# Kernel tail: residual and row statistics of the last column block done in two halves, and the final output stores spread over two queues

A Trainium2 kernel in Tile, reviewed for correctness before it was run.

## The reference

~~~python
import jax, jax.numpy as jnp
from jax import lax
import numpy as np
D_MODEL = 2048
BATCH = 1
SEQ = 512
DEPTH = 1
D_MIX = D_MODEL
RWKV_HEAD_DIM = 64
RWKV_WIDTH = D_MODEL // 2
RWKV_HEADS = RWKV_WIDTH // RWKV_HEAD_DIM
RWKV_DECAY_RANK = 64
RWKV_ICLR_RANK = 64
RWKV_GN_EPS = 64e-5
MOBA_HEAD_DIM = 128
MOBA_WIDTH = D_MODEL // 4
MOBA_HEADS = MOBA_WIDTH // MOBA_HEAD_DIM
MOBA_BLOCK = 256
MOBA_TOPK = 3
MOBA_Q_CHUNK = 16
GLA_WIDTH = D_MODEL // 4
GLA_KEY_WIDTH = GLA_WIDTH // 2
GLA_HEADS = 4
GLA_KEY_DIM = GLA_KEY_WIDTH // GLA_HEADS
GLA_VALUE_DIM = GLA_WIDTH // GLA_HEADS
GLA_GATE_RANK = 16
GLA_GATE_TEMP = 16.0
GLA_CHUNK = 64
NORM_EPS = 1e-6
RWKV_SHIFT_SIZES = (RWKV_WIDTH, RWKV_WIDTH, RWKV_WIDTH, RWKV_DECAY_RANK, RWKV_ICLR_RANK)
RWKV_SHIFT_COLS = 3 * RWKV_WIDTH + RWKV_DECAY_RANK + RWKV_ICLR_RANK
IN_SIZES = (RWKV_SHIFT_COLS, RWKV_WIDTH,
            MOBA_WIDTH, MOBA_WIDTH, MOBA_WIDTH, MOBA_WIDTH,
            GLA_KEY_WIDTH, GLA_KEY_WIDTH, GLA_WIDTH, GLA_WIDTH, GLA_GATE_RANK)
D_IN = RWKV_SHIFT_COLS + RWKV_WIDTH + 4 * MOBA_WIDTH + 2 * GLA_KEY_WIDTH + 2 * GLA_WIDTH + GLA_GATE_RANK
kernel_name = 'hybrid_rwkv7_moba_gla_parallel_heads'
def _split(t, sizes):
    offsets = np.cumsum(np.array(sizes))[:-1].tolist()
    return jnp.split(t, offsets, axis=-1)
def _rmsnorm(x, w):
    xf = x.astype(jnp.float32)
    y = xf * lax.rsqrt(jnp.mean(xf * xf, axis=-1, keepdims=True) + NORM_EPS)
    return (y * w.astype(jnp.float32)).astype(x.dtype)
def _rwkv7_mix(p_shift, g, mu, w0, w2, a0, a2, k_k, k_a, r_k, ln_w, ln_b):
    B, S, _ = p_shift.shape
    H, N = RWKV_HEADS, RWKV_HEAD_DIM
    p = p_shift.astype(jnp.float32)
    prev = jnp.pad(p, ((0, 0), (1, 0), (0, 0)))[:, :-1]
    p = p + mu * (prev - p)
    r, k, v, wd, ad = _split(p, RWKV_SHIFT_SIZES)
    w = w0 + jnp.tanh(wd) @ w2
    w = -jax.nn.softplus(-w) - 0.5
    decay = jnp.exp(-jnp.exp(w))
    a = jax.nn.sigmoid(a0 + ad @ a2)
    r, k, v, decay, a = (t.reshape(B, S, H, N) for t in (r, k, v, decay, a))
    kk = k * k_k.reshape(H, N)
    kk = kk * lax.rsqrt(jnp.maximum(jnp.sum(kk * kk, axis=-1, keepdims=True), 1e-24))
    k = k * (1.0 + (a - 1.0) * k_a.reshape(H, N))
    a_vec = -kk
    b_vec = kk * a
    def step(state, inp):
        r_t, w_t, k_t, v_t, a_t, b_t = inp
        sa = jnp.einsum('bhvk,bhk->bhv', state, a_t)
        state = (state * w_t[:, :, None, :] + sa[..., None] * b_t[:, :, None, :]
                 + v_t[..., None] * k_t[:, :, None, :])
        return state, jnp.einsum('bhvk,bhk->bhv', state, r_t)
    xs = (jnp.moveaxis(r, 1, 0), jnp.moveaxis(decay, 1, 0), jnp.moveaxis(k, 1, 0),
          jnp.moveaxis(v, 1, 0), jnp.moveaxis(a_vec, 1, 0), jnp.moveaxis(b_vec, 1, 0))
    _, y = lax.scan(step, jnp.zeros((B, H, N, N), jnp.float32), xs)
    y = jnp.moveaxis(y, 0, 1)
    mean = jnp.mean(y, axis=-1, keepdims=True)
    var = jnp.mean(jnp.square(y - mean), axis=-1, keepdims=True)
    y = (y - mean) * lax.rsqrt(var + RWKV_GN_EPS) * ln_w.reshape(H, N) + ln_b.reshape(H, N)
    y = y + jnp.sum(r * k * r_k, axis=-1, keepdims=True) * v
    return y.reshape(B, S, RWKV_WIDTH) * jax.nn.silu(g.astype(jnp.float32))
def _moba_mix(q, k, v, g):
    B, S, _ = q.shape
    H, D = MOBA_HEADS, MOBA_HEAD_DIM
    n_blocks = -(-S // MOBA_BLOCK)
    s_pad = n_blocks * MOBA_BLOCK
    def heads(t):
        t = t.astype(jnp.float32).reshape(B, S, H, D).transpose(0, 2, 1, 3)
        return jnp.pad(t, ((0, 0), (0, 0), (0, s_pad - S), (0, 0)))
    qh, kh, vh = heads(q), heads(k), heads(v)
    kb = kh.reshape(B, H, n_blocks, MOBA_BLOCK, D)
    vb = vh.reshape(B, H, n_blocks, MOBA_BLOCK, D)
    k_mean = jnp.mean(kb, axis=3)
    q_block = jnp.arange(s_pad) // MOBA_BLOCK
    past = jnp.arange(n_blocks)[None, :] < q_block[:, None]
    gate = jnp.where(past, jnp.einsum('bhsd,bhnd->bhsn', qh, k_mean), -jnp.inf)
    topk = min(MOBA_TOPK, n_blocks)
    _, sel = lax.top_k(gate, topk)
    sel_valid = sel < q_block[None, None, :, None]
    scale = D ** -0.5
    bi = jnp.arange(B)[:, None, None, None]
    hi = jnp.arange(H)[None, :, None, None]
    def chunk(i):
        start = i * MOBA_Q_CHUNK
        q_c = lax.dynamic_slice_in_dim(qh, start, MOBA_Q_CHUNK, axis=2)
        sel_c = lax.dynamic_slice_in_dim(sel, start, MOBA_Q_CHUNK, axis=2)
        val_c = lax.dynamic_slice_in_dim(sel_valid, start, MOBA_Q_CHUNK, axis=2)
        blk = start // MOBA_BLOCK
        k_own = lax.dynamic_slice_in_dim(kh, blk * MOBA_BLOCK, MOBA_BLOCK, axis=2)
        v_own = lax.dynamic_slice_in_dim(vh, blk * MOBA_BLOCK, MOBA_BLOCK, axis=2)
        k_sel = kb[bi, hi, sel_c]
        v_sel = vb[bi, hi, sel_c]
        s_sel = jnp.einsum('bhqd,bhqnjd->bhqnj', q_c, k_sel) * scale
        s_sel = jnp.where(val_c[..., None], s_sel, -jnp.inf)
        s_sel = s_sel.reshape(B, H, MOBA_Q_CHUNK, topk * MOBA_BLOCK)
        q_pos = start + jnp.arange(MOBA_Q_CHUNK)
        k_pos = blk * MOBA_BLOCK + jnp.arange(MOBA_BLOCK)
        s_own = jnp.einsum('bhqd,bhjd->bhqj', q_c, k_own) * scale
        s_own = jnp.where(k_pos[None, :] <= q_pos[:, None], s_own, -jnp.inf)
        p = jax.nn.softmax(jnp.concatenate([s_sel, s_own], axis=-1), axis=-1)
        p_sel = p[..., :topk * MOBA_BLOCK].reshape(B, H, MOBA_Q_CHUNK, topk, MOBA_BLOCK)
        p_own = p[..., topk * MOBA_BLOCK:]
        return (jnp.einsum('bhqnj,bhqnjd->bhqd', p_sel, v_sel)
                + jnp.einsum('bhqj,bhjd->bhqd', p_own, v_own))
    o = lax.map(chunk, jnp.arange(s_pad // MOBA_Q_CHUNK))
    o = o.transpose(1, 2, 0, 3, 4).reshape(B, H, s_pad, D)[:, :, :S]
    o = o.transpose(0, 2, 1, 3).reshape(B, S, MOBA_WIDTH)
    return o * jax.nn.silu(g.astype(jnp.float32))
def _gla_mix(q, k, v, g, gate_low, a_up, a_b, norm_w):
    B, S, _ = q.shape
    H, DK, DV, C = GLA_HEADS, GLA_KEY_DIM, GLA_VALUE_DIM, GLA_CHUNK
    n = S // C
    log_a = jax.nn.log_sigmoid(gate_low.astype(jnp.float32) @ a_up + a_b) / GLA_GATE_TEMP
    def chunks(t, d):
        return t.astype(jnp.float32).reshape(B, n, C, H, d).transpose(0, 3, 1, 2, 4)
    qc = chunks(q, DK) * (DK ** -0.5)
    kc, vc, la = chunks(k, DK), chunks(v, DV), chunks(log_a, DK)
    b = jnp.cumsum(la, axis=3)
    b_last = b[:, :, :, -1:, :]
    qe = qc * jnp.exp(b)
    ke = kc * jnp.exp(-b)
    kd = kc * jnp.exp(b_last - b)
    causal = jnp.tril(jnp.ones((C, C), dtype=bool))
    att = jnp.where(causal, jnp.einsum('bhncd,bhnjd->bhncj', qe, ke), 0.0)
    o_intra = jnp.einsum('bhncj,bhnje->bhnce', att, vc)
    ds = jnp.einsum('bhncd,bhnce->bhnde', kd, vc)
    dec = jnp.exp(b_last[:, :, :, 0, :])
    def step(state, inp):
        ds_n, dec_n = inp
        return dec_n[..., None] * state + ds_n, state
    _, s_prev = lax.scan(step, jnp.zeros((B, H, DK, DV), jnp.float32),
                         (jnp.moveaxis(ds, 2, 0), jnp.moveaxis(dec, 2, 0)))
    s_prev = jnp.moveaxis(s_prev, 0, 2)
    o = o_intra + jnp.einsum('bhncd,bhnde->bhnce', qe, s_prev)
    o = o.transpose(0, 2, 3, 1, 4).reshape(B, S, H, DV)
    o = o * lax.rsqrt(jnp.mean(o * o, axis=-1, keepdims=True) + NORM_EPS) * norm_w
    return o.reshape(B, S, GLA_WIDTH) * jax.nn.silu(g.astype(jnp.float32))
def setup_inputs(seed: int = 0) -> dict:
    key = jax.random.key(seed)
    ks = jax.random.split(key, 20)
    f32 = jnp.float32
    nrm = lambda k_, shape, s: jax.random.normal(k_, shape, f32) * s
    return {
        'x': nrm(ks[0], (BATCH, SEQ, D_MODEL), 1.0),
        'norm_w': 1.0 + nrm(ks[1], (DEPTH, D_MODEL), 0.02),
        'w_in': nrm(ks[2], (DEPTH, D_MODEL, D_IN), D_MODEL ** -0.5),
        'w_out': nrm(ks[3], (DEPTH, D_MIX, D_MODEL), 0.5 * D_MIX ** -0.5),
        'rwkv_mu': jax.random.uniform(ks[4], (DEPTH, RWKV_SHIFT_COLS), f32),
        'rwkv_w0': jax.random.uniform(ks[5], (DEPTH, RWKV_WIDTH), f32, -4.0, 0.0),
        'rwkv_w2': nrm(ks[6], (DEPTH, RWKV_DECAY_RANK, RWKV_WIDTH), 0.1),
        'rwkv_a0': nrm(ks[7], (DEPTH, RWKV_WIDTH), 0.1),
        'rwkv_a2': nrm(ks[8], (DEPTH, RWKV_ICLR_RANK, RWKV_WIDTH), RWKV_ICLR_RANK ** -0.5),
        'rwkv_k_k': 0.85 + nrm(ks[9], (DEPTH, RWKV_WIDTH), 0.05),
        'rwkv_k_a': 1.0 + nrm(ks[10], (DEPTH, RWKV_WIDTH), 0.05),
        'rwkv_r_k': nrm(ks[11], (DEPTH, RWKV_HEADS, RWKV_HEAD_DIM), 0.1),
        'rwkv_ln_w': 1.0 + nrm(ks[12], (DEPTH, RWKV_WIDTH), 0.02),
        'rwkv_ln_b': nrm(ks[13], (DEPTH, RWKV_WIDTH), 0.02),
        'gla_a_up': nrm(ks[14], (DEPTH, GLA_GATE_RANK, GLA_KEY_WIDTH), GLA_GATE_RANK ** -0.5),
        'gla_a_b': nrm(ks[15], (DEPTH, GLA_KEY_WIDTH), 0.1),
        'gla_norm_w': 1.0 + nrm(ks[16], (DEPTH, GLA_VALUE_DIM), 0.02),
        'final_norm_w': 1.0 + nrm(ks[17], (D_MODEL,), 0.02),
    }
def reference(x, norm_w, w_in, w_out, rwkv_mu, rwkv_w0, rwkv_w2, rwkv_a0, rwkv_a2,
              rwkv_k_k, rwkv_k_a, rwkv_r_k, rwkv_ln_w, rwkv_ln_b,
              gla_a_up, gla_a_b, gla_norm_w, final_norm_w):
    for l in range(DEPTH):
        h = _rmsnorm(x, norm_w[l])
        p = h @ w_in[l]
        (p_rwkv, g_a, q_b, k_b, v_b, g_b,
         q_c, k_c, v_c, g_c, low_c) = _split(p, IN_SIZES)
        y_a = _rwkv7_mix(p_rwkv, g_a, rwkv_mu[l], rwkv_w0[l], rwkv_w2[l], rwkv_a0[l], rwkv_a2[l],
                         rwkv_k_k[l], rwkv_k_a[l], rwkv_r_k[l], rwkv_ln_w[l], rwkv_ln_b[l])
        y_b = _moba_mix(q_b, k_b, v_b, g_b)
        y_c = _gla_mix(q_c, k_c, v_c, g_c, low_c, gla_a_up[l], gla_a_b[l], gla_norm_w[l])
        mix = jnp.concatenate([y_a, y_b, y_c], axis=-1).astype(x.dtype)
        x = x + mix @ w_out[l]
    return _rmsnorm(x, final_norm_w)
_first_inputs = setup_inputs
def setup_inputs(seed=0):
    import zlib
    import numpy as np
    out = dict(_first_inputs(seed))
    spreads = {}
    factors = {'norm_w': 5.067,
     'rwkv_w2': 11.854,
     'rwkv_a0': 6.64,
     'rwkv_k_k': 64.0,
     'rwkv_k_a': 5.195,
     'rwkv_ln_w': 64.0,
     'rwkv_ln_b': 64.0,
     'gla_a_up': 3.779,
     'gla_a_b': 64.0,
     'gla_norm_w': 64.0,
     'final_norm_w': 7.967,
     'rwkv_w0': 3.238}
    for name, (base, spread) in spreads.items():
        noise = np.random.default_rng([zlib.crc32(name.encode()), seed]).standard_normal(out[name].shape)
        drawn = base * np.exp(spread * noise) if base else spread * noise
        out[name] = __import__('jax').numpy.asarray(drawn.astype(out[name].dtype))
    for name, factor in factors.items():
        out[name] = (out[name] * factor).astype(out[name].dtype)
    return out
_narrow_inputs = setup_inputs
def setup_inputs(seed=0):
    out = dict(_narrow_inputs(seed))
    wider = {'rwkv_k_k': 7.42,
     'rwkv_ln_w': 8.3,
     'rwkv_ln_b': 7.8,
     'gla_norm_w': 11.16,
     'final_norm_w': 3.17}
    for name, times in wider.items():
        mean = out[name].mean()
        out[name] = (mean + times * (out[name] - mean)).astype(out[name].dtype)
    return out
_drawn_inputs = setup_inputs
def setup_inputs(seed=0):
    import zlib
    import numpy as np
    out = dict(_drawn_inputs(seed))
    spreads = {}
    factors = {}
    for name, (base, spread) in spreads.items():
        noise = np.random.default_rng([zlib.crc32(name.encode()), seed]).standard_normal(out[name].shape)
        drawn = base * np.exp(spread * noise) if base else spread * noise
        out[name] = __import__('jax').numpy.asarray(drawn.astype(out[name].dtype))
    for name, factor in factors.items():
        out[name] = (out[name] * factor).astype(out[name].dtype)
    return out
~~~

## The kernel before

This version passed the check below.

Parts that the change does not touch are left out, as marked.

~~~python
import math
from contextlib import ExitStack
import numpy as np
import concourse.bass as bass
import concourse.tile as tile
from concourse import mybir
from concourse._compat import with_exitstack
F32 = mybir.dt.float32
F32R = mybir.dt.float32r
I32 = mybir.dt.int32
AF = mybir.ActivationFunctionType
ALU = mybir.AluOpType
AX = mybir.AxisListType
S, D = 512, 2048
KT = D // 128
C = 64
NC = S // C
DECAY = math.exp(-0.5)
SHIFT = 3200
NORM_EPS = 1e-6
GN_EPS = 64e-5
C_R, C_K, C_V, C_WD, C_GA = 0, 1024, 2048, 3072, 3200
C_QB, C_KB, C_VB, C_GB = 4224, 4736, 5248, 5760
C_QC, C_KC, C_VC, C_GC, C_LOW = 6272, 6528, 6784, 7296, 7808
P_NW, P_MU, P_W0, P_A0, P_KK, P_KA, P_RK, P_LW, P_LB, P_GB, P_GN = 0, 16, 41, 49, 57, 65, 73, 81, 89, 97, 99
NPAR = 100
K_ID, K_MI, K_MS, K_CM, K_BD, K_HS = 0, 128, 192, 256, 384, 512
NCST = 514
ORDER = """wdad k0 ga0 k1 r0 ga1 r1 v0 gq0 low v1 gk0 gv0 gg0 k2 gv1 k3 r2 gg1 ga2 r3 gk1 gq1 gg2 v2 gv2 ga3 v3 gv3 k5 k4 mg0 gg3 r4 r5 v4 mk0 mq0 ga4 ga5 v5 k6 mv0 mq1 mk1 mg1 r6 k7 mv1 r7 v6 mq2 ga6 mk2 mv2 v7 mg2 mk3 mq3 mv3 mg3 ga7"""
FIRST = {"wdad": C_WD, "low": C_LOW, "k": C_K, "r": C_R, "v": C_V, "ga": C_GA, "gq": C_QC, "gk": C_KC, "gv": C_VC,
# ... lines 31 to 34 left out
JOBS = [(n, first_column(n)) for n in ORDER.split()]
K_ORDER = [0, 1, 12, 13, 2, 3, 14, 15, 8, 9, 4, 5, 10, 6, 7, 11]
N_FIRST = 3
NGB = 4
SKEW = (0, 5, 12, 30)
MARGIN, BACKLOG, PATIENCE = 0.1, 3.5, 4.0
TABLES = {AF.Exp: "exp", AF.Sigmoid: "sig", AF.Tanh: "sig", AF.Silu: "silu", AF.Sqrt: "sqrt", AF.Ln: "ln"}
class Clock:
# ... lines 43 to 47 left out
    def pe(self, cost, tiling):
        old, self.tiling = self.tiling, tiling
        if old != tiling:
            whole = (old in "rf") + (tiling in "rf")
            cost += 0.1 + 0.1 * (whole == 1) - 0.1 * (old == "r" and tiling == "f")
        return self.add("pe", cost)
    def add(self, eng, cost, dep=0.0):
        c = self.cur
        if c is not None:
            dep = max(dep, c.start, c.end + (0.2 if c.eng != eng else 0.13 if eng != "pe" else 0.0))
        end = self.t[eng] = max(self.t[eng], dep) + cost
        if c is not None:
# ... lines 60 to 70 left out
def tile_hybrid(ctx: ExitStack, tc: tile.TileContext, x, xT, wu, wlow, wout, par, cst, w2a2_d, aup_d, fw, out):
    nc = tc.nc
    ck = Clock()
    pool = ctx.enter_context(tc.tile_pool(name="main", bufs=1))
    psum = ctx.enter_context(tc.tile_pool(name="psum", bufs=1, space=bass.MemoryType.PSUM))
    dram = ctx.enter_context(tc.tile_pool(name="dram", bufs=1, space=bass.MemoryType.DRAM))
    ctx.enter_context(tc.manual_schedule())
    def sb(name, shape, dt=F32, tag=None):
        t_ = pool.tile(list(shape), dt, name=name, tag=tag or name)
# ... lines 80 to 85 left out
    def mm(o, l, r, start=True, stop=True, skip=False):
        m, n = numel(l), numel(r)
        rows, cols = (min(q for q in (32, 64, 128) if q >= v) for v in (l.shape[0], m))
        if rows == cols == 128:
            ck.pe(2 * max(0.105, n / 1200 + 0.0025), "f")
        else:
            ck.pe(2 * (n / 2400 + 0.0025), f"{rows}x{cols}")
        nc.tensor.matmul(o, l, r, start=start, stop=stop, skip_group_check=skip)
    def mmr(o, l, r, start, stop):
# ... lines 95 to 100 left out
    def dcost(*aps):
        ps = any(a.space == bass.MemoryType.PSUM for a in aps if hasattr(a, "space"))
        return ((120 if ps else 60) + numel(aps[0])) / 960
    def tt(o, a, b, op, dep=0.0):
        end = ck.add("dve", dcost(o, a, b), dep)
        nc.vector.tensor_tensor(o, a, b, op=op)
        return end
    def stt(o, a, s, b, op0, op1, accum=None, dep=0.0):
        end = ck.add("dve", dcost(o, a, b), dep)
        if accum is None:
            nc.vector.scalar_tensor_tensor(o, a, s, b, op0=op0, op1=op1)
        else:
            nc.vector.scalar_tensor_tensor(o, a, s, b, op0=op0, op1=op1, accum_out=accum)
        return end
    def ts(o, a, s1, s2, op0, op1=None):
        ck.add("dve", dcost(o, a) / 1.6)
        if op1 is None:
            nc.vector.tensor_scalar(o, a, s1, None, op0=op0)
        else:
            nc.vector.tensor_scalar(o, a, s1, s2, op0=op0, op1=op1)
    def vcopy(o, a):
        ck.add("dve", dcost(o, a) / 1.6)
        nc.vector.tensor_copy(o, a)
    def red(o, a, op=ALU.add):
        ck.add("dve", dcost(a, o))
        nc.vector.tensor_reduce(o, a, axis=AX.X, op=op)
    def act(o, a, f, bias=None, scale=None, accum=None, dep=0.0):
        t = TABLES.get(f)
        cost = 0.1 + numel(a) * 0.00084 + 0.1 * ((bias is not None) + (scale is not None))
        if t is not None and t != ck.table:
            ck.table = t
            cost += 1.3
# ... lines 133 to 136 left out
        if scale is not None:
            kw["scale"] = scale
        if accum is not None:
            kw["accum_out"] = accum
        nc.scalar.activation(o, a, f, **kw)
        return end
    def dma(o, i, lands=2.3):
        if ck.cur is not None:
            t = ck.t["dma"] = max(ck.t["dma"], ck.cur.start, ck.cur.end) + 0.45
            ck.cur.ready = max(ck.cur.ready, t + lands)
        nc.sync.dma_start(o, i)
    hT = [(sb(f"hhi{k}", [128, S], F32R), sb(f"hlo{k}", [128, S], F32R)) for k in range(KT)]
    NRAW, NHL = 3, 4
# ... lines 150 to 163 left out
    AW = sb("AW", [128, NC, 2, 3, C])
    BK = sb("BK", [128, NC, 2, 2, C])
    BKt = sb("BKt", [128, NC, 2, 128])
    VS = sb("VS", [128, NC, 2, 2, C])
    ARB = sb("ARB", [128, NC, 2, 2, C])
# ... lines 169 to 189 left out
    NR = sq2[0:64].rearrange("p (i t) -> p i t", i=32)
# ... lines 191 to 203 left out
    consts = sb("consts", [128, NCST])
    pbuf = [sb(f"pbuf{i}", [128, S + 1]) for i in range(2)]
    sel = sb("sel", [128, 130], F32R)
    blockd, hsel = sel[:, 0:128], sel[:, 128:130]
# ... lines 208 to 211 left out
    PC = sb("PC", [128, NC, 2])
# ... lines 213 to 223 left out
    gb = [psum.tile([128, 512], F32, name=f"gb{i}") for i in range(NGB)]
    sbk = [psum.tile([128, 512], F32, name=f"sb{i}") for i in range(8 - NGB)]
    free_banks, bank_free = list(range(8 - NGB)), [0.0] * (8 - NGB)
    Ld = dram.tile([128, 2, NC, C], F32, name="Ld")
    Nd = dram.tile([4, S], F32, name="Nd")
    lowd = dram.tile([32, S], F32, name="lowd")
    Td = dram.tile([64, 32, 32], F32, name="Td")
    Xd = dram.tile([32, 32, 32], F32, name="Xd")
    mixd = [dram.tile([128, S], F32, name=f"mix{k}") for k in range(KT)]
    mix_ready = [False] * KT
    projected_all, direct = [False], set()
    def mixed(k, u):
        if projected_all[0]:
# ... lines 237 to 239 left out
            direct.add(k)
        else:
            dma(mixd[k], u)
        mix_ready[k] = True
    sides = []
    jobs = {n: Job(n) for n, _ in JOBS}
    def runnable(s):
        if s.done or s.cond is not None and not s.cond():
            return False
        s.ready = max([s.ready] + [flag_at.get(n, 0.0) for n in getattr(s.cond, "flags", ())])
# ... lines 250 to 260 left out
    def pump():
        for s in 2 * list(sides):
            now = ck.t["pe"]
            if runnable(s) and s.ready + MARGIN <= now and ck.t["dve"] < now + BACKLOG and ck.t["act"] < now + BACKLOG:
                resume(s)
        sides[:] = [s for s in sides if not s.done]
# ... lines 267 to 280 left out
    def bank(n=1, tiling=None, patience=PATIENCE):
        if tiling is not None and ck.tiling != tiling:
            limit = ck.t["pe"] + patience
            yield lambda: ck.tiling == tiling or forcing[0] or ck.t["pe"] > limit
# ... lines 285 to 292 left out
        if ck.cur.start + MARGIN > ck.t["pe"]:
            yield None
        return got[0] if n == 1 else got
    def release(i):
        bank_free[i] = ck.cur.ready
        free_banks.append(i)
    def projected(name):
# ... lines 300 to 302 left out
        return j
    def evac(name, dst, rows=128):
        yield flag("rstd")
        j = yield from projected(name)
        ck.cur.start = max(ck.cur.start, j.end)
        j.free_at = tt(dst, j.bank[:rows], rstd_b[:rows], ALU.mult)
        j.free = True
        yield None
# ... lines 311 to 320 left out
    def after(n, q):
        return None if q < 0 else flag(f"{n}{q}")
    def rsqrt(v, r, scale, e):
        ts(v, v, scale, e, ALU.mult, ALU.add)
        n = numel(v)
        ck.add("pool", 0.6 + 0.17 * n)
        nc.gpsimd.tensor_tensor(r, v, mhalf[:, 0:n], op=ALU.pow)
        yield None
    def stats():
# ... lines 330 to 342 left out
        flags["rstd"] = True
    def shift_mix(p, m, dst, rows=slice(0, 128)):
        act(dst[rows], p[rows, 1:S + 1], AF.Copy, scale=omu[rows, m:m + 1])
        yield None
        stt(dst[rows], p[rows, 0:S], params[rows, P_MU + m:P_MU + m + 1], dst[rows], ALU.mult, ALU.add)
        yield None
    def start_track():
        yield flag("rstd")
        yield from evac("wdad", pbuf[0][:, 1:S + 1])
        yield from shift_mix(pbuf[0], 24, s1)
        act(s1[0:64], s1[0:64], AF.Tanh)
        act(wd[0:64], s1[0:64], AF.Copy)
# ... lines 355 to 396 left out
    def pair_k(q, j):
# ... lines 398 to 401 left out
        kx = s3[j]
        yield from shift_mix(pbuf[j], 8 + pr, kx)
        act(s4, kx, AF.Copy, scale=col(P_KK, pr))
        act(s5, kx, AF.Square, scale=col(P_KK, pr))
        spawn(f"norms{pr}", key_norms(q, j))
        tt(s1, s2, s0, ALU.mult)
        yield None
        tt(BK[0:64, :, j, 0, :], c3(s4)[0:64], c3(s1)[0:64], ALU.mult)
        tt(BK[64:128, :, j, 1, :], c3(s4)[64:128], c3(s1)[64:128], ALU.mult)
        ts(s2, s2, col(P_KA, pr), oka[:, pr:pr + 1], ALU.mult, ALU.add)
        yield None
        tt(kx, kx, s2, ALU.mult)
# ... lines 414 to 422 left out
    def take_k(pr, j):
        yield from evac(f"k{pr}", pbuf[j][:, 1:S + 1])
        flags[f"k{pr}"] = True
    def pair_r(pr, j):
        yield from evac(f"r{pr}", pbuf[j][:, 1:S + 1])
        yield from shift_mix(pbuf[j], pr, s0)
        tt(AW[:, :, j, 1, :], s0.rearrange("p (c t) -> p c t", t=C), Pb[:, :, 1:C + 1], ALU.mult)
        stt(s3[j], s3[j], col(P_RK, pr), s0, ALU.mult, ALU.mult)
        yield None
    def pair_v(pr, j):
        yield from evac(f"v{pr}", pbuf[j][:, 1:S + 1])
        yield from shift_mix(pbuf[j], 16 + pr, vT)
        yield from parts(s3[j])
        b = yield from bank()
# ... lines 437 to 446 left out
        pb = sbk[b].rearrange("p (w n) -> p w n", w=4)
        for h, r in ((0, slice(64, 128)), (1, slice(0, 64))):
            for odd in range(2):
                act(VS[r, odd:NC:2, j, h, :], pb[64 * odd:64 * odd + 64, :, C * h:C * h + C], AF.Copy)
        release(b)
        yield None
    def a_stage(q, c):
# ... lines 454 to 461 left out
        yield None
        cs = slice(c, c + 2)
        act(Lt[0:64, :, cs], pa[0:64, :, :, 0:64].rearrange("p c r t -> p r c t"), AF.Copy)
        act(Lt[64:128, :, cs], pb[64:128, :, :, 64:128].rearrange("p c r t -> p r c t"), AF.Copy)
# ... lines 466 to 486 left out
    def key_norms(q, j):
# ... lines 488 to 491 left out
        lock[0] = False
        ts(n2t, sbk[b][0:2], 1e-24, -1.0, ALU.max, ALU.mult)
        release(b)
        yield None
# ... lines 496 to 511 left out
    def solve():
# ... lines 513 to 550 left out
        for h in range(2):
            r = slice(64 * h + 32, 64 * h + 64)
            vcopy(Gs[r], pb[r])
        release(b)
# ... lines 555 to 561 left out
        for h in range(2):
            r = slice(64 * h, 64 * h + 32)
            vcopy(Ttf[r, :, 32:64], pb[r])
        release(b)
        yield None
    def y_products(q, cp, bs):
        ps = [sbk[b][:, 0:128].rearrange("p (r n) -> p r n", r=2) for b in bs]
        cs = [(2 * cp, slice(0, 64)), (2 * cp + 1, slice(64, 128))]
        for j in range(2):
            for h in range(2):
                for c, r in cs:
                    mm(ps[h][r, j], ARB[:, c, j, h], VS[:, c, j, h], start=(j == 0), stop=(c == 0), skip=True)
        for j in range(2):
            for h in range(2):
                hr = slice(64 * h, 64 * h + 64)
                for c, r in cs:
                    if c:
# ... lines 579 to 594 left out
    def chain(q):
# ... lines 596 to 598 left out
        for c in range(NC):
            b = yield from bank()
            pw = sbk[b][:, 0:128].rearrange("p (r n) -> p r n", r=2)
            for j in range(2):
                if c:
                    mm(pw[0:64, j], AW[:, c, j, 0], VS[:, c, j, 0])
                    mm(pw[64:128, j], AW[:, c, j, 2], VS[:, c, j, 1])
                else:
                    mm(pw[0:64, j], AW[64:128, c, j, 0], VS[64:128, c, j, 0])
                    mm(pw[64:128, j], AW[0:64, c, j, 2], VS[0:64, c, j, 1])
# ... lines 609 to 613 left out
            for j in range(2):
                for h in range(2):
                    r = slice(64 * h, 64 * h + 64)
                    mm(pw[r, j], Tt[r, j, c], Wsb[r, j])
            vcopy(VS[0:64, c, :, 0, :], pw[0:64])
# ... lines 619 to 622 left out
            if c < NC - 1:
                if c % 2 and len(free_banks) >= 3:
                    b, *yb = yield from bank(3)
                else:
                    b = yield from bank()
                pw = sbk[b][:, 0:128].rearrange("p (r n) -> p r n", r=2)
                for j in range(2):
                    for h in range(2):
                        r = slice(64 * h, 64 * h + 64)
                        mm(pw[r, j], BKt[:, c, j, r], VS[:, c, j, h])
                if yb is not None:
# ... lines 634 to 637 left out
                if c:
                    tt(Stmp, pw, Sn[c % 3], ALU.add)
                else:
                    vcopy(Stmp, pw)
                release(b)
# ... lines 643 to 650 left out
    def group_norm(q):
# ... lines 652 to 654 left out
        red(gn[:, 0], y)
        ts(gn[:, 0], gn[:, 0], 1.0 / C, None, ALU.mult)
        tt(y, y, gn[:, 0, :, None].to_broadcast([128, 16, C]), ALU.subtract)
        yield None
        act(ysq, Yqf, AF.Square)
        yield None
        red(gn[:, 1], ysq.rearrange("p (g n) -> p g n", n=C))
# ... lines 662 to 734 left out
    def gla(g):
# ... lines 736 to 747 left out
        if g == 0:
            yield from evac("low", lowT, rows=32)
            dma(lowd, lowT)
        else:
            dma(lowT, lowd)
            yield None
        b = yield from bank()
        mm(sbk[b], aup, lowT)
        act(fb[0], sbk[b], AF.Abs, bias=col(P_GB, g))
        ts(fb[1], sbk[b], col(P_GB, g), 0.0, ALU.add, ALU.min)
        release(b)
        yield None
# ... lines 760 to 781 left out
        kt = fb[1].rearrange("p (c n) -> p c n", n=64)
        yield from by_chunks(fb[4], [(h, [kt], slice(64 * h, 64 * h + 64)) for h in range(2)])
        b = yield from bank(1, "64x64")
        for c in range(NC):
            for h in range(2):
                r, s_ = slice(64 * h, 64 * h + 64), slice(C * c, C * c + C)
                mm(sbk[b][r, s_], fb[5][r, s_], fb[3][r, s_])
            if c % 4 == 3:
# ... lines 790 to 800 left out
        V = Vt()
        for i in range(2):
            yield from evac(f"gv{2 * g + i}", fb[6])
            yield from by_chunks(fb[6], [(i, vt, slice(0, 128))])
        spawn(f"gg{2 * g + 1}", gate(1, fb[6]))
        for w in range(4):
            b = yield from bank(1, "64x64")
            for e in range(2):
                for h in range(2):
                    r = slice(64 * h, 64 * h + 64)
                    mm(sbk[b][r, 128 * e:128 * e + 128], kt[r, 2 * w + e], V[r, 2 * w + e])
            yield None
            for e in range(2):
# ... lines 814 to 819 left out
                if e == 0:
                    yield None
                    bo = yield from bank(2, "64x64")
                    for e2 in range(2):
                        for h in range(2):
                            hr, c2 = slice(64 * h, 64 * h + 64), 2 * w + e2
                            o = sbk[bo[h]][64 * e2:64 * e2 + 64, 0:128]
                            mm(o, att[hr, c2], V[hr, c2], start=True, stop=(c2 == 0))
# ... lines 828 to 835 left out
        for i in range(2):
            act(fb[1], fo[i], AF.Square)
            yield None
            red(small[:, 8 + 4 * i:12 + 4 * i], t3(fb[1]))
# ... lines 840 to 856 left out
    def moba(h):
# ... lines 858 to 861 left out
        def window(w, p, pT):
# ... lines 863 to 868 left out
            red(sm[:, 0:1], sbk[b][:, :n], ALU.max)
            ts(sm[:, 1:2], sm[:, 0:1], -sc, None, ALU.mult)
            yield None
            act(p[:, :n], sbk[b][:, :n], AF.Exp, bias=sm[:, 1:2], scale=sc, accum=sm[:, 2:3])
            release(b)
            yield None
            ck.add("dve", 0.1)
            nc.vector.reciprocal(sm[:, 3:4], sm[:, 2:3])
            ts(p[:, :n], p[:, :n], sm[:, 3:4], None, ALU.mult)
            yield None
            b = yield from bank(1, "f")
# ... lines 880 to 932 left out
    for g in range(4):
# ... lines 934 to 936 left out
        for i, n in enumerate(first[1:]):
            if g == 2 and i == 1:
                items.append(("sq", 0))
            add_unit(("in", n, g))
            if (g, i) in ((2, 1), (3, 0), (3, 1)):
                items.append(("sq", g + i - 2 if g == 2 else g + i - 1))
    for n, _ in JOBS[N_FIRST:]:
        if n == "low":
# ... lines 945 to 960 left out
    loaded, split_done = 0, 0
    x_items = [i for i, (kind, n) in enumerate(items) if kind == "x" and n >= 4]
    rest = [i for i in range(len(items)) if i not in x_items and items[i][0] != "sq"]
    x_items += [i for i in range(len(items)) if items[i][0] == "sq"]
    load_order, taken = rest[:7], 7
# ... lines 966 to 975 left out
    def slot(u):
# ... lines 977 to 979 left out
        if i not in last_slots:
            tags = places[i]
            ts_ = [sb(f"late{i}{j}", [128, 1024 // len(tags)], F32R, tag=t) for j, t in enumerate(tags)]
            last_slots[i] = ts_ if len(ts_) == 2 else (ts_[0][:, 0:512], ts_[0][:, 512:1024])
        return last_slots[i]
    def load(i):
        kind, n = items[i]
        dep = 0.0
        if kind == "sq":
            rows = x[128 * n:128 * n + 128]
            nc.sync.dma_start(xtok[n], rows)
            ck.t["dma"] += 2.7
            load_end[i] = ck.t["dma"] + 2.0
            return
        if kind == "x":
            o, src = xraw[n], xT[128 * n:128 * n + 128]
            ck.t["dma"] -= 0.07
        else:
            slot = slot_of[i]
            o = raws[slot % NRAW]
# ... lines 1000 to 1004 left out
            elif u[0] == "low":
                o, src = o[:, 0:KT * 16], wlow
            else:
                k = K_ORDER[u[2]]
                src = wout[128 * k:128 * k + 128, 512 * u[1]:512 * u[1] + 512]
        nc.sync.dma_start(o, src)
        ck.t["dma"] = max(ck.t["dma"], dep) + 0.75
        load_end[i] = ck.t["dma"] + 2.0
    def square(tb, dep):
        act(xtok[tb], xtok[tb], AF.Square, accum=rst[:, tb:tb + 1], dep=dep)
        squares[0] += 1
    mix_end, fetched, placed = {}, [0], [0]
    def fetch_mixes(upto):
        while fetched[0] < upto and mix_ready[K_ORDER[fetched[0]]]:
            n = fetched[0]
            if K_ORDER[n] not in direct:
                nc.sync.dma_start(hT[n][1].bitcast(F32), mixd[K_ORDER[n]])
                ck.t["dma"] = max(ck.t["dma"], ck.t["pe"]) + 0.75
                mix_end[n] = ck.t["dma"] + 2.0
            fetched[0] += 1
    def place_mixes(must, may):
        cur, ck.cur = ck.cur, None
        while placed[0] < KT:
            n = placed[0]
            k = K_ORDER[n]
            if n <= must:
                force(lambda: mix_ready[k], f"mix {k}")
                fetch_mixes(n + 1)
            elif n > may or n >= fetched[0] or mix_end.get(n, 0.0) > ck.t["pe"]:
                break
            if k not in direct:
                hi, lo = hT[n]
                e = act(hi, lo.bitcast(F32), AF.Copy, dep=mix_end[n])
                tt(lo, lo.bitcast(F32), hi.bitcast(F32), ALU.subtract, dep=e + 0.2)
            placed[0] += 1
        ck.cur = cur
    def split(i):
        kind, n = items[i]
        dep = load_end[i]
        if kind == "sq":
            square(n, dep)
            return
        if kind == "x":
            r, (hi, lo) = xraw[n], hT[n]
            act(hi, r, AF.Copy, scale=col(P_NW, n), dep=dep)
            split_end[i] = stt(lo, r, col(P_NW, n), hi.bitcast(F32), ALU.mult, ALU.subtract,
                               dep=max(dep, ck.t["act"] + 0.2))
            return
        r = raws[slot_of[i] % NRAW]
        if kind == "w":
            dep = max(dep, unit_end.get(n - (NHL if n < n_last else KT), 0.0))
        if kind == "w" and units[n][0] == "low":
            v = wl2[:, 0:KT * 32].rearrange("p (k s n) -> p k s n", k=KT, s=2)
            rv = r[:, 0:KT * 16].rearrange("p (k n) -> p k n", k=KT)
            hi, lo, r = v[:, :, 0], v[:, :, 1], rv
        else:
            hi, lo = slot(n)
        e = act(hi, r, AF.Copy, dep=dep)
        split_end[i] = tt(lo, r, hi.bitcast(F32), ALU.subtract, dep=e + 0.2)
    def advance(u):
        nonlocal loaded, split_done
        cur, ck.cur = ck.cur, None
        last = item_of[min(u, len(units) - 1)]
        while split_done <= last:
            while loaded < len(items):
                i = load_order[loaded]
                if slot_of.get(i, 0) >= NRAW and last_in_slot[slot_of[i] - NRAW] >= split_done:
                    break
                load(i)
                loaded += 1
            split(split_done)
            split_done += 1
        ck.cur = cur
    def begin(u):
        if u < n_last - NHL:
            advance(u + NHL - 1)
        elif u < n_last:
            advance(min(n_last + 3 * (u - n_last + NHL), n_last + KT - NHL) - 1)
        else:
            advance(n_last + KT - 1)
        ck.t["pe"] = max(ck.t["pe"], split_end[item_of[u]] + 0.1)
    nc.scalar.dma_start(params, par)
    nc.gpsimd.memset(mhalf, -0.5)
    nc.scalar.activation(rst[:, 0:1], mhalf[:, 0:1], AF.Copy)
    nc.vector.memset(att, 0.0)
    for i in range(2):
        nc.gpsimd.memset(pbuf[i][:, 0:1], 0.0)
    nc.vector.tensor_scalar(omu, params[:, P_MU:P_MU + 25], -1.0, 1.0, op0=ALU.mult, op1=ALU.add)
    nc.vector.tensor_scalar(oka, params[:, P_KA:P_KA + 8], -1.0, 1.0, op0=ALU.mult, op1=ALU.add)
    for z in (a2lo, w2lo):
        nc.vector.tensor_copy(z, att.rearrange("p a t -> p (a t)")[:, 0:128])
    nc.gpsimd.memset(Pb[:, :, 0:1], 1.0)
    spawn("stats", stats())
    spawn("start", start_track())
    nc.gpsimd.memset(Tt, 0.0)
    spawn("rwkv0", rwkv(0))
    spawn("gates0", gates(0))
    spawn("others", others())
    in_bank, bank_job, n_started = {}, [None] * NGB, 0
    def wait_free(old):
        force(lambda: jobs[old].free, f"evacuation of {old}")
        ck.t["pe"] = max(ck.t["pe"], jobs[old].free_at + 0.1)
    def job_bank(n):
        nonlocal n_started
        if n not in in_bank:
            i = n_started % NGB
            n_started += 1
            old = bank_job[i]
            if old is not None:
                wait_free(old)
            bank_job[i] = n
            in_bank[n] = gb[i]
            jobs[n].bank = gb[i]
        return in_bank[n]
    for u in range(n_in):
        begin(u)
        if u == 1:
            nc.sync.dma_start(consts, cst)
            load_w2a2(0)
        kind, n, g = units[u]
        o = job_bank(n)
        if kind == "low":
            for k in range(KT):
                w = wl2[:, 32 * k:32 * k + 128]
                mmr(o, w, hT[k][0], k == 0, False)
                mmr(o, w, hT[k][1], False, k == KT - 1)
                pump()
        else:
            hi, lo = his[u % NHL], los[u % NHL]
            for i in range(4):
                k = 4 * g + i
                s_ = slice(128 * i, 128 * i + 128)
                mmr(o, hi[:, s_], hT[k][0], k == 0, False)
                mmr(o, hi[:, s_], hT[k][1], False, False)
                mmr(o, lo[:, s_], hT[k][0], False, k == KT - 1)
                pump()
        unit_end[u] = ck.t["pe"]
        if g == 3 or kind == "low":
            jobs[n].done, jobs[n].end = True, ck.t["pe"]
        if u >= n_in - 4:
            fetch_mixes(4 * g + 4)
            place_mixes(-1, KT)
    projected_all[0] = True
    ys = [BKf, BKtf, VSf, ARBf]
    fwt = AWf[:, 0:D]
    def products(u, tb, n, o):
        hi, lo = slot(u)
        s_ = slice(128 * tb, 128 * tb + 128)
        mmr(o, hT[n][0][:, s_], hi, n == 0, False)
        mmr(o, hT[n][0][:, s_], lo, False, False)
        mmr(o, hT[n][1][:, s_], hi, False, n == KT - 1)
        pump()
    def residual(cb, tb, o):
        y = ys[tb][:, 512 * cb:512 * cb + 512]
        tt(y, o, fb[(cb % 2) * 4 + tb], ALU.add)
        act(pbuf[0][:, 0:S], y, AF.Square, accum=stat[:, tb, cb:cb + 1])
        return y
    def load_x(cb):
        for tb in range(4):
            nc.sync.dma_start(fb[(cb % 2) * 4 + tb], x[128 * tb:128 * tb + 128, 512 * cb:512 * cb + 512])
    oldest = [gb[(n_started + i) % NGB] for i in range(NGB)]
    waiting = [bank_job[(n_started + i) % NGB] for i in range(NGB)]
    x_loaded = 0
    for cb in range(3):
        banks = oldest if cb % 2 == 0 else sbk
        order = [(n, tb) for n in range(KT) for tb in range(4)]
        if cb == 0:
            order[:8] = [(0, 0), (0, 1), (0, 2), (1, 0), (1, 1), (1, 2), (0, 3), (1, 3)]
        for i, (n, tb) in enumerate(order):
            u = n_in + cb * KT + n
            if tb == 0 and not (cb == 0 and n == 1):
                begin(u)
                if cb == 0:
                    fetch_mixes(KT)
                    place_mixes(n + 1, n + 6)
            if cb == 0 and n == 0:
                wait_free(waiting[tb])
            if tb == 0 and n >= 8 and x_loaded < cb + 1 and (cb or not sides or n == KT - 3):
                x_loaded += 1
                if cb == 0:
                    force(lambda: not sides, "side work")
                    nc.gpsimd.dma_start(fwt, fw.rearrange("(o d) -> o d", o=1).to_broadcast([128, D]))
                load_x(cb)
            products(u, tb, n, banks[tb])
            if tb == 3:
                unit_end[u] = ck.t["pe"]
        for tb in range(4):
            y = residual(cb, tb, banks[tb])
            nc.gpsimd.tensor_tensor(y, y, fwt[:, 512 * cb:512 * cb + 512], op=ALU.mult)
    load_x(3)
    part, v, r = rst[:, 0:4], stat[:, :, 3], rst[:, 4:8]
    red(part, stat[:, :, 0:3])
    ts(part, part, 1.0 / D, NORM_EPS, ALU.mult, ALU.add)
    def scaled(tb):
        y, rt, rows = ys[tb], r[:, tb:tb + 1], out[128 * tb:128 * tb + 128]
        for i, q in ((2, 0), (3, 1)):
            s_, z = slice(512 * i, 512 * i + 512), slice(512 * q, 512 * q + 512)
            if i == 2:
                ts(y[:, s_], y[:, s_], rt, None, ALU.mult)
            else:
                stt(y[:, s_], y[:, s_], rt, fwt[:, s_], ALU.mult, ALU.mult)
            act(y[:, z], y[:, z], AF.Copy, scale=rt)
            nc.sync.dma_start(rows[:, s_], y[:, s_])
            nc.sync.dma_start(rows[:, z], y[:, z])
    order = sorted((n + SKEW[tb] * n / (KT - 1), tb, n) for n in range(KT) for tb in range(4))
    due = {}
    for i, (_, tb, n) in enumerate(order):
        if i in due:
            scaled(due[i])
        if tb == 0:
            begin(n_last + n)
        products(n_last + n, tb, n, sbk[tb])
        if n == KT - 1:
            residual(3, tb, sbk[tb])
            ts(v[:, tb:tb + 1], v[:, tb:tb + 1], 1.0 / D, part[:, tb:tb + 1], ALU.mult, ALU.add)
            nc.gpsimd.tensor_tensor(r[:, tb:tb + 1], v[:, tb:tb + 1], mhalf[:, 0:1], op=ALU.pow)
            due[i + 5] = tb
    scaled(3)
def arrange(inputs):
    f = {k: np.asarray(v) for k, v in inputs.items()}
    x = np.ascontiguousarray(f["x"][0])
    w = f["w_in"][0]
    tiles = [w[:, c:c + 128].reshape(4, 4, 128, 128).transpose(0, 2, 1, 3).reshape(4, 128, 512)
             for n, c in JOBS if n != "low"]
    low = w[:, C_LOW:C_LOW + 16].reshape(KT, 128, 16).transpose(1, 0, 2).reshape(128, KT * 16)
    par = np.zeros((128, NPAR), np.float32)
    for base, name in ((P_NW, "norm_w"), (P_MU, "rwkv_mu"), (P_W0, "rwkv_w0"), (P_A0, "rwkv_a0"), (P_KK, "rwkv_k_k"),
                       (P_KA, "rwkv_k_a"), (P_RK, "rwkv_r_k"), (P_LW, "rwkv_ln_w"), (P_LB, "rwkv_ln_b"),
                       (P_GB, "gla_a_b"), (P_GN, "gla_norm_w")):
        v = f[name][0].reshape(-1, 128).T
        par[:, base:base + v.shape[1]] = v
    cst = np.zeros((128, NCST), np.float32)
    i, t = np.arange(128)[:, None], np.arange(C)[None, :]
    cst[:, K_ID:K_ID + 128] = np.eye(128)
    cst[:, K_MI:K_MI + C] = t >= i % C
    cst[:, K_MS:K_MS + C] = t > i % C
    n = np.arange(128)[None, :]
    cst[:, K_BD:K_BD + 128] = n // 64 == i // 64
    cst[:, K_CM:K_CM + 128] = np.where(n > i, -1e30, 0.0)
    for h in range(2):
        cst[64 * h:64 * h + 64, K_HS + h] = 1.0
    w2a2 = np.stack([np.tile(f[k][0].reshape(64, 8, 128), (2, 1, 1)) for k in ("rwkv_w2", "rwkv_a2")], axis=2)
    return {
        "x": x,
        "xT": np.ascontiguousarray(x.T),
        "wu": np.ascontiguousarray(np.concatenate(tiles)),
        "wlow": np.ascontiguousarray(low),
        "wout": np.ascontiguousarray(f["w_out"][0]),
        "par": par,
        "cst": cst,
        "w2a2": np.ascontiguousarray(w2a2.reshape(128, 2048)),
        "aup": np.concatenate([f["gla_a_up"][0], f["gla_a_up"][0]]),
        "fw": np.ascontiguousarray(f["final_norm_w"]),
    }
def kernel(**inputs):
    import concourse.bacc as _bacc
    from concourse.bass_utils import run_bass_kernel_spmd as _run
    nc = _bacc.Bacc("TRN2", target_bir_lowering=False, num_devices=1)
    arrays, args = {}, []
    for name, a in arrange(inputs).items():
        arrays[f"in_{name}_dram"] = a
        args.append(nc.dram_tensor(f"in_{name}_dram", a.shape, mybir.dt.from_np(a.dtype), kind="ExternalInput").ap())
    args.append(nc.dram_tensor("out_0_dram", (S, D), F32, kind="ExternalOutput").ap())
    with tile.TileContext(nc) as tc:
        tile_hybrid(tc, *args)
    r = _run(nc, [arrays], core_ids=[0])
    return r.results[0]["out_0_dram"].reshape(1, S, D)
~~~

## The change

The change is meant to shorten the serial tail after the last output-projection matmuls. For each token block, the residual add and the squared sum of the last 512 columns are split into two 256-column halves. The first half's sum is folded into `part` and the second into `v`, so the power on GpSimd still sees the full mean square plus epsilon. For the last token block, one of the two final stores is issued from the Scalar queue so that the Sync queue does not issue all four.

~~~diff
--- before.py
+++ after.py
@@ -1204,9 +1204,9 @@
             else:
                 stt(y[:, s_], y[:, s_], rt, fwt[:, s_], ALU.mult, ALU.mult)
             act(y[:, z], y[:, z], AF.Copy, scale=rt)
             nc.sync.dma_start(rows[:, s_], y[:, s_])
-            nc.sync.dma_start(rows[:, z], y[:, z])
+            (nc.scalar if tb == 3 and q else nc.sync).dma_start(rows[:, z], y[:, z])
     order = sorted((n + SKEW[tb] * n / (KT - 1), tb, n) for n in range(KT) for tb in range(4))
     due = {}
     for i, (_, tb, n) in enumerate(order):
         if i in due:
@@ -1214,10 +1214,15 @@
         if tb == 0:
             begin(n_last + n)
         products(n_last + n, tb, n, sbk[tb])
         if n == KT - 1:
-            residual(3, tb, sbk[tb])
-            ts(v[:, tb:tb + 1], v[:, tb:tb + 1], 1.0 / D, part[:, tb:tb + 1], ALU.mult, ALU.add)
+            for i in range(2):
+                h = slice(256 * i, 256 * i + 256)
+                y = ys[tb][:, 1536 + 256 * i:1792 + 256 * i]
+                tt(y, sbk[tb][:, h], fb[4 + tb][:, h], ALU.add)
+                act(pbuf[0][:, h], y, AF.Square, accum=v[:, tb:tb + 1])
+                o = part if i == 0 else v
+                ts(o[:, tb:tb + 1], v[:, tb:tb + 1], 1.0 / D, part[:, tb:tb + 1], ALU.mult, ALU.add)
             nc.gpsimd.tensor_tensor(r[:, tb:tb + 1], v[:, tb:tb + 1], mhalf[:, 0:1], op=ALU.pow)
             due[i + 5] = tb
     scaled(3)
 def arrange(inputs):
~~~

## The check

The check is the build for the chip, then a run in the instruction-level simulator with its race detector on. The run must end, and the outputs must be finite and agree with the reference within bounds. The ways it can end:

A. it passes
B. a data race: two accesses to the same memory (SBUF, PSUM or DRAM) that nothing orders, a PSUM bank conflict among them
C. a semaphore race: a wait that different increments can meet, or an increment or clear that is not ordered with a wait and can change what the wait sees
D. deadlock or hang: instructions wait on each other for ever, whether the build finds the cycle, the simulator stops, or the run times out
E. NaN or inf turns up in an output or on the way
F. wrong values: finite, but they differ from the reference by more than the check allows
G. a read of memory that was never written or still holds another tile's data, or an access out of bounds
H. the build refuses the kernel: no space, an operand or instruction that the hardware rules do not allow, or a check of the builder such as low-precision accumulation
I. the chip stops the program with an error

## The review, before the run

**Least trusted place: loop variables in the last matmul loop.** The outer loop is `for i, (_, tb, n) in enumerate(order):`. Its `i` keys the deferred stores through `if i in due: scaled(due[i])` and `due[i + 5] = tb`. The new block inside it is `for i in range(2):`. Python gives this loop no scope of its own, so after it `i` is 1. `due[i + 5] = tb` therefore always writes `due[6]`.

Working it out with `SKEW = (0, 5, 12, 30)` and KT = 16, the sort keys are n, 4n/3, 1.8n and 3n for the four token blocks:
- Block 0 reaches n = 15 with key 15. Before it come 15 + 12 + 9 + 5 = 41 entries, so outer `i` = 41.
- Block 1 (key 20) has 16 + 15 + 12 + 7 = 50 before it, so `i` = 50.
- Block 2 (key 27) has 16 + 16 + 15 + 9 = 56 before it, so `i` = 56.
- Block 3 ends at `i` = 63.

The old code set `due` at 46, 55, 61 and 68. The first three fired inside the loop, and the trailing `scaled(3)` covered the last. Now `due` is empty until outer index 41 and holds only key 6 afterwards. `enumerate` restores `i` to 42 and upward on the next trip, so the test never matches.

`scaled(0)`, `scaled(1)` and `scaled(2)` are never emitted; only `scaled(3)` is. No other line shown writes `out`: its slices are taken only in `scaled` as `rows`. Output rows 0 to 383 are never stored, and only rows 384 to 511 are.

**Consequence.** Nothing on the chip reads those rows, so no instruction faults or waits. The build sees only fewer instructions. The simulator's never-written memory is NaN, so three quarters of the returned output should be NaN. If the output buffer were instead handed over zeroed, the result would be finite and wrong.

**Checked and found safe**
- Slices: `1536 + 256 * i : 1792 + 256 * i` covers columns 1536 to 2047. `fb[4 + tb]` matches the old `(cb % 2) * 4 + tb` for cb = 3, filled by `load_x(3)`.
- PSUM: `sbk[tb]` is read after that block's final accumulating matmul (`n == KT - 1`). Both halves are Vector reads of one bank, ordered by Tile after the matmul.
- Statistics: `part` becomes sum0/D + part, where part already holds the first three blocks plus `NORM_EPS`. `v` then becomes sum1/D + part, so the algebra is right. The second `accum=v[...]` overwrites `v` after the first `ts` has read it, a write-after-read that Tile tracks.
- In-place `ts` on `v` and on `part` has identical input and output columns. Columns of different `tb` are disjoint.
- `pbuf[0][:, h]` is a scratch output, written and never read.
- `r[:, tb:tb + 1]` on GpSimd reads `v` after the second `ts`. It touches SBUF only.
- The store on `nc.scalar` is a plain fp32 copy, legal on that queue, and `params` is already loaded from it. It waits on the Scalar scaling of `y[:, z]` through Tile, and its DRAM region is disjoint from the other three stores.
- The names `h`, `y` and `o` reused in the block do not disturb `scaled` or `products`, which bind their own. `r`, `v` and `part` are not rebound. Side work was already forced to finish in column block 0.
- Semaphores and slots: none are managed by hand here, and no new tiles are allocated.

Everything except the overwritten index closes. The index fault is certain from the text, and only the way it is reported is open.

Chances: A 1%, B 1%, C 0.5%, D 1%, E 69%, F 16%, G 10%, H 1%, I 0.5%.

Forecast: E.

## The result

The version produced NaN or inf.

~~~text
output 0 (1, 512, 2048): relative error nan (under 2e-2 is asked for); farthest at (0, 0, 0): nan for -4.291962146759033; 786432 of 1048576 elements are not finite
~~~

## Why

**The fault.** The last matmul loop is headed `for i, (_, tb, n) in enumerate(order):`. Its index `i` schedules the deferred stores: `if i in due: scaled(due[i])` at the top of a trip and `due[i + 5] = tb` at the end of a block's last trip. The change puts `for i in range(2):` between the two. Python gives the inner loop no scope of its own, so it rebinds the same `i` and leaves it at 1. Every registration becomes `due[6] = tb`.

**The arithmetic.** With `SKEW = (0, 5, 12, 30)` and KT = 16, the sort keys for blocks 0 to 3 are n, 4n/3, 1.8n and 3n.
- Block 0 reaches n = 15 with key 15, after 15 + 12 + 9 + 5 = 41 entries, so at index 41.
- Block 1 reaches it with key 20, after 16 + 15 + 12 + 7 = 50 entries.
- Block 2 reaches it with key 27, after 16 + 16 + 15 + 9 = 56 entries.
- Block 3 ends the list at index 63.

The old code registered 46, 55, 61 and 68. The first three keys fired inside the loop, and the trailing `scaled(3)` served block 3.

In the new code `due` is empty while the index runs from 0 to 41. From then on it holds only key 6, which block 1, block 2 and block 3 overwrite in turn. `enumerate` resumes at 42, so no later trip tests 6. `scaled(0)`, `scaled(1)` and `scaled(2)` are never called, and no instruction is generated for them.

**From there to the message.** `scaled` is the only function shown that writes `out`. Rows 0 to 383 are therefore never stored, and the simulator fills never-written memory with NaN. Three blocks of 128 rows by 2048 columns are 786432 elements, exactly the reported "786432 of 1048576 elements are not finite". The reported position (0, 0, 0) lies in block 0. The final statistics for those blocks are still computed; their scaling by `r` and their stores are missing.

**The repair.** No repaired version is shown. The smallest one gives the inner loop another name (not run):

~~~python
for p in range(2):
    h = slice(256 * p, 256 * p + 256)
    y = ys[tb][:, 1536 + 256 * p:1792 + 256 * p]
    ...
    o = part if p == 0 else v
~~~

The elided lines stay as they are, and `due[i + 5] = tb` then sees the outer index again. Keys 46, 55 and 61 return, and with them the three calls. That removes the cause; initialising the output buffer would only make the result finite and wrong.

**Lines with nothing to do with it.** The choice of queue in `(nc.scalar if tb == 3 and q else nc.sync).dma_start(...)` affects only block 3, which is stored. The split residual add, the two squares and the two `ts` calls do not touch `due`. Only the name of the loop around them does the harm.

**What the evidence does not settle.** The relative error is nan, so nothing printed says whether rows 384 to 511 agree with the reference. The count fits those rows being finite, no more. Whether the half-width statistics and the Scalar-queue store are right, in particular whether the second `accum=v[:, tb:tb + 1]` replaces the first sum, is argued from the code and untested by this run.

## On a chip

Yes: the three calls are missing when the program is generated, so on a chip rows 0 to 383 of the output would keep whatever the buffer held before, three quarters of the result. This rests on the code alone; NaN as the visible sign comes from the simulator's fill of unwritten memory.

## The review in hindsight

The review was right, in cause and in letter. The deciding step was to follow the loop variable past the end of the new block: "Python gives this loop no scope of its own, so after it `i` is 1." It then computed the trips at which each block finishes (41, 50, 56 and 63), which showed that key 6 is always registered too late to match. Its count of rows 0 to 383 agrees with the reported number of non-finite elements.

The step from missing stores to NaN was made with the simulator's fill of unwritten memory. The other outcome, a zeroed output buffer, was named and given a smaller chance.

One closed item was stated more firmly than the shown material allows: "The second `accum=v[...]` overwrites `v`". No line printed shows whether the accumulator output replaces or adds to its destination, and the failed run does not test it. That has no bearing on the fault found.

## What to carry to other kernels

When a change adds an inner loop to a long Python loop that generates a kernel, compare every name it binds with the names the outer body still uses after it, above all indices that key deferred work. A lost deferred call may leave no broken instruction behind, only missing ones, as here, so count how often each output region is stored over all trips. When a run reports a number of non-finite elements, divide it by the size of a store: here it gave twelve stores of 128 rows by 512 columns, exactly three blocks of 128 rows.
